# Feed-forward stage: token blocks built on demand, split point between plain and seven-product columns moved, start-up DMA queues and the planner's DMA model revised

A Trainium2 kernel in Tile, reviewed for correctness before it was run.

## The reference

~~~python
import jax, jax.numpy as jnp
from jax import lax
import numpy as np
D_MODEL = 1024
BATCH = 1
SEQ = 512
DEPTH = 1
RET_HEADS = 4
RET_HEAD_DIM = 128
RET_WIDTH = RET_HEADS * RET_HEAD_DIM
RET_CHUNK = 128
RET_ROPE_BASE = 10000.0
ATT_HEADS = 8
ATT_HEAD_DIM = 64
ATT_WIDTH = ATT_HEADS * ATT_HEAD_DIM
ATT_ROT_DIM = ATT_HEAD_DIM // 4
ATT_ROPE_BASE = 500000.0
MOBA_BLOCK = 256
MOBA_TOPK = 3
QUERY_BLOCK = 128
MIX_WIDTH = RET_WIDTH + ATT_WIDTH
IN_WIDTH = 4 * RET_WIDTH + 3 * ATT_WIDTH
FFN_DIM = 2816
NORM_EPS = 1e-6
kernel_name = "hybrid_retention_moba_macaron"
def _rms(x, w=None):
    xf = x.astype(jnp.float32)
    y = xf * lax.rsqrt(jnp.mean(xf * xf, axis=-1, keepdims=True) + NORM_EPS)
    if w is not None:
        y = y * w.astype(jnp.float32)
    return y.astype(x.dtype)
def _rope(x, theta, rot_dim):
    s = x.shape[1]
    half = rot_dim // 2
    inv_freq = theta ** (-jnp.arange(half, dtype=jnp.float32) * 2.0 / rot_dim)
    ang = jnp.arange(s, dtype=jnp.float32)[:, None] * inv_freq[None, :]
    cos = jnp.cos(ang)[None, :, None, :]
    sin = jnp.sin(ang)[None, :, None, :]
    xf = x.astype(jnp.float32)
    x1 = xf[..., :half]
    x2 = xf[..., half:rot_dim]
    out = jnp.concatenate([x1 * cos - x2 * sin, x2 * cos + x1 * sin, xf[..., rot_dim:]], axis=-1)
    return out.astype(x.dtype)
def _swiglu(h, w_gate, w_up, w_down):
    return (jax.nn.silu(h @ w_gate) * (h @ w_up)) @ w_down
def _retention(q, k, v):
    b, s, h, d = q.shape
    c = RET_CHUNK
    n = s // c
    log_g = jnp.log(1.0 - 2.0 ** (-5.0 - jnp.arange(h, dtype=jnp.float32)))
    i = jnp.arange(c, dtype=jnp.float32)
    diff = i[:, None] - i[None, :]
    inner_decay = jnp.where(diff[None] >= 0,
                            jnp.exp(jnp.maximum(diff, 0.0)[None] * log_g[:, None, None]), 0.0)
    q_decay = jnp.exp((i[None, :] + 1.0) * log_g[:, None])[None, :, :, None]
    k_decay = jnp.exp((c - 1.0 - i[None, :]) * log_g[:, None])[None, :, :, None]
    chunk_decay = jnp.exp(c * log_g)[None, :, None, None]
    def to_chunks(t):
        return t.reshape(b, n, c, h, d).transpose(1, 0, 3, 2, 4)
    def step(state, qkv):
        qc, kc, vc = qkv
        scores = jnp.einsum('bhid,bhjd->bhij', qc, kc) * inner_decay
        o = jnp.einsum('bhij,bhjd->bhid', scores, vc)
        o = o + jnp.einsum('bhid,bhde->bhie', qc, state) * q_decay
        state = state * chunk_decay + jnp.einsum('bhjd,bhje->bhde', kc * k_decay, vc)
        return state, o
    state0 = jnp.zeros((b, h, d, d), jnp.float32)
    _, o = lax.scan(step, state0, (to_chunks(q), to_chunks(k), to_chunks(v)))
    return o.transpose(1, 0, 3, 2, 4).reshape(b, s, h, d)
def _moba(q, k, v):
    b, s, h, dh = q.shape
    bs = MOBA_BLOCK
    qb = QUERY_BLOCK
    nb = -(-s // bs)
    pad = nb * bs - s
    nq = s // qb
    n_sel = min(MOBA_TOPK, nb)
    scale = dh ** -0.5
    qh = q.transpose(0, 2, 1, 3)
    kh = jnp.pad(k.transpose(0, 2, 1, 3), ((0, 0), (0, 0), (0, pad), (0, 0)))
    vh = jnp.pad(v.transpose(0, 2, 1, 3), ((0, 0), (0, 0), (0, pad), (0, 0)))
    k_blocks = kh.reshape(b, h, nb, bs, dh)
    v_blocks = vh.reshape(b, h, nb, bs, dh)
    k_mean = jnp.mean(k_blocks.astype(jnp.float32), axis=3)
    own = jnp.arange(s) // bs
    gate = jnp.einsum('bhsd,bhnd->bhsn', qh.astype(jnp.float32), k_mean)
    past = jnp.arange(nb)[None, :] < own[:, None]
    gate = jnp.where(past, gate, -jnp.inf)
    _, idx = lax.top_k(gate, n_sel)
    valid = idx < own[:, None]
    def blocks(t):
        t = t.reshape(b, h, nq, qb, *t.shape[3:])
        t = jnp.moveaxis(t, 2, 1)
        return t.reshape(b * nq, h, qb, *t.shape[4:])
    batch_id = jnp.repeat(jnp.arange(b), nq)
    qblk_id = jnp.tile(jnp.arange(nq), b)
    head_ix = jnp.arange(h)[:, None, None]
    def attend(args):
        qi, idx_i, valid_i, bi, ji = args
        kb = k_blocks[bi]
        vb = v_blocks[bi]
        k_sel = kb[head_ix, idx_i]
        v_sel = vb[head_ix, idx_i]
        own_blk = (ji * qb) // bs
        k_own = lax.dynamic_index_in_dim(kb, own_blk, axis=1, keepdims=False)
        v_own = lax.dynamic_index_in_dim(vb, own_blk, axis=1, keepdims=False)
        s_sel = jnp.einsum('hqd,hqnkd->hqnk', qi, k_sel).astype(jnp.float32) * scale
        s_sel = jnp.where(valid_i[..., None], s_sel, -jnp.inf)
        s_own = jnp.einsum('hqd,hkd->hqk', qi, k_own).astype(jnp.float32) * scale
        q_pos = ji * qb + jnp.arange(qb)
        k_pos = own_blk * bs + jnp.arange(bs)
        s_own = jnp.where(k_pos[None, None, :] <= q_pos[None, :, None], s_own, -jnp.inf)
        logits = jnp.concatenate([s_sel.reshape(h, qb, n_sel * bs), s_own], axis=-1)
        p = jax.nn.softmax(logits, axis=-1).astype(qi.dtype)
        p_sel = p[..., :n_sel * bs].reshape(h, qb, n_sel, bs)
        p_own = p[..., n_sel * bs:]
        return (jnp.einsum('hqnk,hqnkd->hqd', p_sel, v_sel)
                + jnp.einsum('hqk,hkd->hqd', p_own, v_own))
    out = lax.map(attend, (blocks(qh), blocks(idx), blocks(valid), batch_id, qblk_id))
    return out.reshape(b, nq, h, qb, dh).transpose(0, 1, 3, 2, 4).reshape(b, s, h * dh)
def setup_inputs(seed: int = 0) -> dict:
    key = jax.random.key(seed)
    ks = jax.random.split(key, 16)
    L = DEPTH
    def w(k, shape, fan_in):
        return jax.random.normal(k, shape, jnp.float32) * fan_in ** -0.5
    def gain(k, shape):
        return 1.0 + 0.02 * jax.random.normal(k, shape, jnp.float32)
    return {
        "x": jax.random.normal(ks[0], (BATCH, SEQ, D_MODEL), jnp.float32),
        "ffn1_norm_w": gain(ks[1], (L, D_MODEL)),
        "ffn1_w_gate": w(ks[2], (L, D_MODEL, FFN_DIM), D_MODEL),
        "ffn1_w_up": w(ks[3], (L, D_MODEL, FFN_DIM), D_MODEL),
        "ffn1_w_down": w(ks[4], (L, FFN_DIM, D_MODEL), FFN_DIM),
        "mix_norm_w": gain(ks[5], (L, D_MODEL)),
        "w_in": w(ks[6], (L, D_MODEL, IN_WIDTH), D_MODEL),
        "ret_out_beta": gain(ks[7], (L, RET_WIDTH)),
        "q_norm_w": gain(ks[8], (L, ATT_HEAD_DIM)),
        "k_norm_w": gain(ks[9], (L, ATT_HEAD_DIM)),
        "att_out_beta": gain(ks[10], (L, ATT_WIDTH)),
        "w_out": w(ks[11], (L, MIX_WIDTH, D_MODEL), MIX_WIDTH),
        "ffn2_norm_w": gain(ks[12], (L, D_MODEL)),
        "ffn2_w_gate": w(ks[13], (L, D_MODEL, FFN_DIM), D_MODEL),
        "ffn2_w_up": w(ks[14], (L, D_MODEL, FFN_DIM), D_MODEL),
        "ffn2_w_down": w(ks[15], (L, FFN_DIM, D_MODEL), FFN_DIM),
    }
def reference(x, ffn1_norm_w, ffn1_w_gate, ffn1_w_up, ffn1_w_down, mix_norm_w, w_in,
              ret_out_beta, q_norm_w, k_norm_w, att_out_beta, w_out,
              ffn2_norm_w, ffn2_w_gate, ffn2_w_up, ffn2_w_down):
    b, s, _ = x.shape
    R = RET_WIDTH
    A = ATT_WIDTH
    for l in range(DEPTH):
        x = x + 0.5 * _swiglu(_rms(x, ffn1_norm_w[l]), ffn1_w_gate[l], ffn1_w_up[l], ffn1_w_down[l])
        hn = _rms(x, mix_norm_w[l])
        proj = hn @ w_in[l]
        rq = proj[..., 0:R].reshape(b, s, RET_HEADS, RET_HEAD_DIM)
        rk = proj[..., R:2 * R].reshape(b, s, RET_HEADS, RET_HEAD_DIM)
        rv = proj[..., 2 * R:3 * R].reshape(b, s, RET_HEADS, RET_HEAD_DIM)
        rg = proj[..., 3 * R:4 * R]
        o0 = 4 * R
        aq = proj[..., o0:o0 + A].reshape(b, s, ATT_HEADS, ATT_HEAD_DIM)
        ak = proj[..., o0 + A:o0 + 2 * A].reshape(b, s, ATT_HEADS, ATT_HEAD_DIM)
        av = proj[..., o0 + 2 * A:o0 + 3 * A].reshape(b, s, ATT_HEADS, ATT_HEAD_DIM)
        rq = _rope(rq, RET_ROPE_BASE, RET_HEAD_DIM)
        rk = _rope(rk, RET_ROPE_BASE, RET_HEAD_DIM) * (RET_HEAD_DIM ** -0.5)
        ret = _retention(rq.astype(jnp.float32), rk.astype(jnp.float32), rv.astype(jnp.float32))
        ret = _rms(ret).reshape(b, s, R).astype(x.dtype)
        ret = ret * jax.nn.silu(rg) * ret_out_beta[l]
        aq = _rope(_rms(aq, q_norm_w[l]), ATT_ROPE_BASE, ATT_ROT_DIM)
        ak = _rope(_rms(ak, k_norm_w[l]), ATT_ROPE_BASE, ATT_ROT_DIM)
        att = _moba(aq, ak, av)
        att = _rms(att.reshape(b, s, ATT_HEADS, ATT_HEAD_DIM)).reshape(b, s, A) * att_out_beta[l]
        x = x + jnp.concatenate([ret, att], axis=-1) @ w_out[l]
        x = x + 0.5 * _swiglu(_rms(x, ffn2_norm_w[l]), ffn2_w_gate[l], ffn2_w_up[l], ffn2_w_down[l])
    return x
_drawn_inputs = setup_inputs
def setup_inputs(seed=0):
    import zlib
    import numpy as np
    out = dict(_drawn_inputs(seed))
    spreads = {}
    factors = {'ffn1_norm_w': 4.677,
     'ret_out_beta': 8.0,
     'q_norm_w': 5.873,
     'k_norm_w': 5.07,
     'att_out_beta': 4.955,
     'ffn2_norm_w': 8.0}
    for name, (base, spread) in spreads.items():
        noise = np.random.default_rng([zlib.crc32(name.encode()), seed]).standard_normal(out[name].shape)
        drawn = base * np.exp(spread * noise) if base else spread * noise
        out[name] = __import__('jax').numpy.asarray(drawn.astype(out[name].dtype))
    for name, factor in factors.items():
        out[name] = (out[name] * factor).astype(out[name].dtype)
    return out
~~~

## The kernel before

This version passed the check below.

Parts that the change does not touch are left out, as marked.

~~~python
import math
from contextlib import ExitStack
import concourse.bass as bass
import concourse.tile as tile
from concourse import mybir
from concourse._compat import with_exitstack
F32 = mybir.dt.float32
F32R = mybir.dt.float32r
BF16 = mybir.dt.bfloat16
AF = mybir.ActivationFunctionType
OP = mybir.AluOpType
S = 512
D = 1024
KB = 8
F = 2816
FB = 22
RH, RD = 4, 128
AH, AD = 8, 64
EPS = 1e-6
NT = S // 128
ORDER = [4, 0, 5, 1, 6, 2, 7, 3]
EARLY = 6
WARM = 8
EVEN = 6
HALF = (22 - EVEN) // 2
PLAIN = 10
EARLY_PARTS = 4
PAIRED = (22 - PLAIN) // 2
DELAYS = {
    "att norm 0": -1252, "att norm 1": 245, "att norm 2": -377, "att norm 3": -1320,
    "att out 0 0": -73, "att out 0 1": -287, "att out 1 0": -333, "att out 1 1": 71,
    "att out 2 0": -358, "att out 2 1": -145, "att out 3 0": -9, "att parts 0": -2592,
    "att parts 1": -1912, "att parts 2": -23, "att parts 3": -314, "att raw 0": 349,
    "att raw 1": -845, "att raw 2": -1954, "att rope 0": -79, "att rope 1": -982,
    "att scores 0 0 0": -69, "att scores 0 0 1": 345, "att scores 0 1 0": -809,
    "att scores 0 1 1": 6, "att scores 1 0 0": -275, "att scores 1 0 1": 138,
    "att scores 1 1 0": -35, "att scores 1 1 1": -318, "att scores 2 0 0": -681,
    "att scores 2 0 1": -689, "att scores 2 1 0": -2864, "att scores 2 1 1": -82,
    "att scores 3 0 0": 161, "att scores 3 0 1": -780, "att scores 3 1 0": -30,
    "att scores 3 1 1": -53, "gate 0": 227, "gate 1": 28, "gate 2": 1772, "gate 3": 406,
    "out 0": 82, "proj 0": 819, "proj 1": 292, "proj 11": -26, "proj 12": 156, "proj 13": 482,
    "proj 14": 279, "proj 15": 426, "proj 16": 131, "proj 18": 389, "proj 19": -141, "proj 2": 325,
    "proj 3": 143, "proj 4": 504, "proj 5": 679, "proj 6": 8, "proj 7": 162, "proj 8": 53,
    "proj 9": 42, "ret out 1": -203, "ret out 2": 171, "ret out 3": 80, "ret rope 0": -747,
    "ret rope 1": 30, "ret rope 3": 59, "ret scores 0": 229, "ret scores 1": -861,
    "ret scores 2": 36, "ret scores 3": 123, "values 0": 399, "values 1": 751,
}
PIECES = {0: 1, 1: 2, 2: 4, 4: 8}
class Plan:
    LAT = {"PE": {"PE": 0.0}, "ACT": {"PE": 275.0, "POOL": 215.0, "DVE": 145.0, "ACT": 145.0},
           "DVE": {"PE": 260.0, "POOL": 205.0, "DVE": 130.0, "ACT": 130.0},
           "POOL": {"PE": 260.0, "POOL": 105.0}, "DMA": {}}
    LAT_ANY = {"PE": 200.0, "ACT": 145.0, "DVE": 145.0, "POOL": 100.0, "DMA": 100.0}
    LAT_FREE, DMA_LAT, WINDOW = 290.0, 2000.0, 900
    class _Engine:
        def __init__(self, plan, name, real):
            self._p, self._n, self._r = plan, name, real
        def __getattr__(self, method):
            return lambda *a, **k: self._p._note(self._n, method, getattr(self._r, method), a, k)
    def __init__(self, tc):
        nc = tc.nc
        self.tc = tc
        for attr, name in (("tensor", "PE"), ("scalar", "ACT"), ("vector", "DVE"),
                           ("gpsimd", "POOL"), ("sync", "DMA")):
            setattr(self, attr, self._Engine(self, name, getattr(nc, attr)))
        self.ops, self.tiles, self.caps, self.hist = [], {}, {}, {}
        self.delay = 0
        self.part = ""
        self.after = None
        self.table = None
        self.table_users = []
    def tile(self, pool, shape, dtype, tag, bufs, stream=None):
        t = pool.tile(shape, dtype, name=tag, tag=tag, bufs=bufs)
        self.caps[tag] = bufs
        keys = [tag] if stream is None else [tag, stream[0]]
        if stream is not None:
            self.caps[stream[0]] = stream[1]
        self.tiles[t.name] = keys
        return t
    @staticmethod
# ... lines 81 to 84 left out
        if bass.MemoryType.PSUM in str(ap.space):
            return (0, 1 << 20, 0, 128)
        row = ap.ap[0][0]
        f0 = ap.offset - p0 * row
        f1 = f0 + 1 + sum(s * (n - 1) for s, n in ap.ap[1:])
        return (f0, f1, p0, p0 + pn)
    def _cost(self, eng, method, out, ins, kwargs):
        n = 1
        for _, k in out.ap[1:]:
            n *= k
        if eng == "POOL" and method == "dma_start":
            return 1100.0
        if eng == "DMA":
            chip = all(bass.MemoryType.DRAM not in str(a.space) for a in [out, *ins])
            return max(650.0 if chip else 480.0, out.nbytes() / 390.0)
        if eng == "PE":
            if method == "transpose":
                return 109.0
            if out.shape and str(ins[0].dtype).endswith("float32"):
                return max(4 * 107.0, n * 1.675)
            return max(107.0, n * 0.4167 + 13.3)
        psum = any(bass.MemoryType.PSUM in str(a.space) for a in ins)
        if eng == "ACT":
            big = max([n] + [self._free(a) for a in ins])
            extra = len(ins) - 1 + (kwargs.get("accum_out") is not None)
            return (50 if psum else 92) + big * 0.833 + 95 * extra
        if eng == "DVE":
            wide = sum(self._free(a) > 1 for a in ins)
            if wide < 2 and not psum and method in ("tensor_copy", "tensor_scalar", "memset"):
                return (128 if n == 1 else 68) + n * 0.521
            return (129 if method == "scalar_tensor_tensor" and psum else 68) + n * 1.042
        return 45 + n * 2.45
    @staticmethod
# ... lines 118 to 122 left out
    def _note(self, eng, method, fn, args, kwargs):
        aps = lambda xs: [x for x in xs if isinstance(x, bass.AP)]
        if "out" in kwargs:
            outs, rest = [kwargs["out"]], list(args)
        else:
            outs, rest = [args[0]], list(args[1:])
        ins = aps(rest) + aps(v for k, v in kwargs.items() if k not in ("out", "accum_out"))
        if kwargs.get("accum_out") is not None:
            outs.append(kwargs["accum_out"])
        i = len(self.ops)
        deps = set()
        tiles = set()
        for aps_, write in ((ins, False), (outs, True)):
            for ap in aps_:
                if ap.name in self.tiles:
                    tiles.add(ap.name)
                r = self._region(ap)
                for (q, w, j) in self.hist.get(ap.name, ()):
                    if (write or w) and j != i and q[0] < r[1] and r[0] < q[1] and q[2] < r[3] and r[2] < q[3]:
                        deps.add(j)
        for aps_, write in ((ins, False), (outs, True)):
            for ap in aps_:
                r = self._region(ap)
                h = self.hist.setdefault(ap.name, [])
                if write:
                    h[:] = [e for e in h if not (r[0] <= e[0][0] and e[0][1] <= r[1] and r[2] <= e[0][2] and e[0][3] <= r[3])]
                h.append((r, write, i))
        if eng == "ACT" and any(f in (AF.Ln, AF.Exp, AF.Silu) for f in args):
            if self.table is not None:
                deps.add(self.table)
            self.table_users.append(i)
        if self.after is not None:
            deps.add(self.after)
        cost = self._cost(eng, method, outs[0], ins, kwargs)
        shared = eng == "POOL" and method != "dma_start" or eng == "DVE" and sum(
            self._free(a) > 1 and bass.MemoryType.PSUM not in str(a.space) for a in ins) > 1
        self.ops.append([eng, cost, lambda: fn(*args, **kwargs), deps, tiles,
                         i + self.delay + DELAYS.get(self.part, 0), self.part, shared])
    def logs_and_exps(self):
        nc = self.tc.nc
        self.ops.append(["ACT", 1283.0, lambda: nc.scalar.preload_act_table_set("natural_log_exp_and_others"),
                         set(self.table_users), set(),
                         len(self.ops) + self.delay + DELAYS.get(self.part, 0), self.part, False])
        self.table = len(self.ops) - 1
        self.table_users = []
    def _order(self):
        import heapq
        ops, n = self.ops, len(self.ops)
        users = {}
        for i, o in enumerate(ops):
            for t in o[4]:
                users.setdefault(t, []).append(i)
        left = {t: len(u) for t, u in users.items()}
        succ = [[] for _ in range(n)]
        need = [0] * n
        for i, o in enumerate(ops):
            need[i] = len(o[3])
            for j in o[3]:
                succ[j].append(i)
        free = dict(self.caps)
        live = set()
        at = [0.0] * n
        engines = ("PE", "ACT", "DVE", "POOL", "DMA")
        ready = {e: [] for e in engines}
        busy = {e: 0.0 for e in engines}
        share = {"DVE": 0.0, "POOL": 0.0}
        for i in range(n):
            if not need[i]:
                heapq.heappush(ready[ops[i][0]], (ops[i][5], i))
        events, order, t = [], [], 0.0
        done, first, over = 0, 0, [False] * n
        while done < n:
            progress = True
            while progress:
                progress = False
                for e in engines:
                    if busy[e] > t:
                        continue
                    skipped, pick = [], None
                    while ready[e]:
                        p, i = heapq.heappop(ready[e])
                        if i > first + self.WINDOW:
                            heapq.heappush(ready[e], (p, i))
                            break
                        if at[i] <= t:
                            new = [x for x in ops[i][4] if x not in live]
                            want = {}
                            for x in new:
                                for k in self.tiles[x]:
                                    want[k] = want.get(k, 0) + 1
                            if all(free[k] >= v for k, v in want.items()):
                                pick = i
                                for x in new:
                                    live.add(x)
                                for k, v in want.items():
                                    free[k] -= v
                                break
                        skipped.append((p, i))
                    for s in skipped:
                        heapq.heappush(ready[e], s)
                    if pick is not None:
                        progress = True
                        order.append(pick)
                        busy[e] = t + ops[pick][1]
                        if ops[pick][7]:
                            other = "POOL" if e == "DVE" else "DVE"
                            busy[e] += max(0.0, share[other] - t)
                            share[e] = busy[e]
                        end = busy[e] + (self.DMA_LAT if e in ("DMA", "POOL") else 0.0)
                        heapq.heappush(events, (busy[e], -1))
                        heapq.heappush(events, (end, pick))
            if not events:
                raise RuntimeError(f"stuck at {t}: {len(order)} of {n}: {free}")
            t, i, *x = heapq.heappop(events)
            now = [(i, x)]
            while events and events[0][0] <= t:
                _, i, *x = heapq.heappop(events)
                now.append((i, x))
            for i, x in now:
                done += self._ended(i, x, t, free, over, left, events, succ, at, need, ready)
            while first < n and over[first]:
                first += 1
        return order, t
    def _ended(self, i, x, t, free, over, left, events, succ, at, need, ready):
        import heapq
        if i == -2:
            for k in self.tiles[x[0]]:
                free[k] += 1
        if i < 0:
            return 0
        ops = self.ops
        over[i] = True
        e = ops[i][0]
        for x in ops[i][4]:
            left[x] -= 1
            if not left[x]:
                heapq.heappush(events, (t + self.LAT_FREE, -2, x))
        for j in succ[i]:
            at[j] = max(at[j], t + self.LAT[e].get(ops[j][0], self.LAT_ANY[e]))
            need[j] -= 1
            if not need[j]:
                heapq.heappush(ready[ops[j][0]], (ops[j][5], j))
                if at[j] > t:
                    heapq.heappush(events, (at[j], -1))
        return 1
    def issue(self):
        order, _ = self._order()
        with self.tc.manual_schedule():
            for i in order:
                self.ops[i][2]()
@with_exitstack
def tile_layer(ctx: ExitStack, tc: tile.TileContext, x_t, cols_in, wg1, wu1, wd1, w_int, w_inn,
               w_o, wg2, wu2, wd2, ctab, rtab, atab, out):
    nc = Plan(tc)
    const = ctx.enter_context(tc.tile_pool(name="const", bufs=1))
    NS = 98
    sp = ctx.enter_context(tc.tile_pool(name="sp", bufs=NS))
    cp = ctx.enter_context(tc.tile_pool(name="cp", bufs=16))
    dp = ctx.enter_context(tc.tile_pool(name="dp", bufs=1, space=bass.MemoryType.DRAM))
    pp = ctx.enter_context(tc.tile_pool(name="pp", bufs=1, space=bass.MemoryType.PSUM))
    SLOTS = {"raw": 12, "sum": 4, "wh": 6, "wl": 6, "keep": 4, "row": 8, "block": 45}
    BANKS = {"p": 2, "s": 2, "t": 3, "o": 1, "a": 2, "b": 2, "c": 2}
    def slot(dt=F32, shape=(128, 512), use=None):
        return nc.tile(sp, list(shape), dt, "s", NS, use and (use, SLOTS[use]))
    def bank(tag):
        return nc.tile(pp, [128, 512], F32, "ps", 8, ("ps_" + tag, BANKS[tag]))
    def col(n):
        return nc.tile(cp, [128, n], F32, "c", 24)
    def f32(ap):
        return ap.bitcast(F32)
    cols = const.tile([128, 34], F32, name="cols")
    NW = [cols[:, 8 * i:8 * i + 8] for i in range(3)]
    BETA_R, BETA_A = cols[:, 24:28], cols[:, 28:32]
    QW, KW = cols[:, 32:33], cols[:, 33:34]
    ct = const.tile([128, 5, 128], F32, name="ct")
    IDENT, MASKT = ct[:, 0, :], ct[:, 1, :]
    cr = const.tile([128, 3, 128], F32R, name="cr")
    HEADM, ONES_R, ONES_D = (cr[:, i, :] for i in range(3))
    lnscale = const.tile([128, 1], F32, name="lnscale")
    nc.vector.memset(lnscale, math.log(AD ** -0.5))
    class Blocks:
        def __init__(self, tiles, each):
            self.tiles, self.each = tiles, each
        def __getitem__(self, at):
            n, k = divmod(at[1], self.each)
            return self.tiles[n][:, k]
    def split_w(src, shape, pieces=None):
        each = 512 // shape[2]
        raws, hs, ls = [], [], []
        for a in range(0, shape[1], each):
            n = min(each, shape[1] - a)
            tiles = slot(use="raw"), slot(F32R, use="wh"), slot(F32R, use="wl")
            raw, h, lo = (t[:, :n * shape[2]].rearrange("p (a b) -> p a b", a=n) for t in tiles)
            for x, to in zip((raw, h, lo), (raws, hs, ls)):
                to.append(x)
            if pieces is None:
                nc.sync.dma_start(raw, src[:, a:a + n])
                nc.scalar.activation(h, raw, AF.Copy)
                nc.vector.tensor_sub(lo, raw, f32(h))
        if pieces is not None:
            def piece(a):
                n, o = a.start // each, slice(a.start % each, a.start % each + a.stop - a.start)
                nc.sync.dma_start(raws[n][:, o], src[:, a])
                nc.scalar.activation(hs[n][:, o], raws[n][:, o], AF.Copy)
                nc.vector.tensor_sub(ls[n][:, o], raws[n][:, o], f32(hs[n][:, o]))
            pieces.append(piece)
        return Blocks(hs, each), Blocks(ls, each)
    def mm3(ps, wh, wl, xh, xl, start, stop):
        nc.tensor.matmul(ps, wh, xh, start=start, stop=False)
        nc.tensor.matmul(ps, wh, xl, start=False, stop=False)
        nc.tensor.matmul(ps, wl, xh, start=False, stop=stop)
    def split(src, n=512, h=None, lo=None, use=None):
        h = slot(F32R, use=use) if h is None else h
        lo = slot(F32R, use=use) if lo is None else lo
        nc.scalar.activation(h[:, :n], src, AF.Copy)
        nc.vector.tensor_sub(lo[:, :n], src, f32(h[:, :n]))
        return h, lo
    def mm2(m, x, tag="s"):
        ps = bank(tag)
        for i, part in enumerate(split(x)):
            nc.tensor.matmul(ps, m, part, start=i == 0, stop=i == 1)
        return ps
    def head_squares(sq):
        ps = bank("s")
        parts = split(sq)
        for i in range(NT):
            for n, part in enumerate(parts):
                nc.tensor.matmul(ps[:, 2 * i:2 * i + 2], part[:, 128 * i:128 * i + 128],
                                 HEADM[:, 0:128:64], start=n == 0, stop=n == 1)
        return ps[:, :2 * NT]
    def rsqrt(v, y=None, a=None, scale=1.0):
        y, a = (slot(), slot()) if y is None else (y, a)
        nc.scalar.activation(y, v, AF.Ln)
        nc.scalar.activation(y, y, AF.Exp, scale=-0.5, bias=0.0 if scale == 1.0 else lnscale)
        nc.scalar.activation(a, y, AF.Square)
        nc.vector.scalar_tensor_tensor(a, a, -0.5 / scale ** 2, v, op0=OP.mult, op1=OP.mult)
        nc.vector.scalar_tensor_tensor(a, a, 1.5, y, op0=OP.add, op1=OP.mult)
        return a
    class Stream:
        def __init__(self, nw):
            self.nw, self.parts, self.ssq = nw, {}, None
        def add(self, kb, x, delay=0):
            self.part(kb, x)
            self.square(x, delay)
        def part(self, kb, x):
            w = self.nw[:, kb:kb + 1]
            h, lo = slot(F32R), slot(F32R)
            nc.scalar.activation(h, x, AF.Copy, scale=w)
            nc.vector.scalar_tensor_tensor(lo, x, w, f32(h), op0=OP.mult, op1=OP.subtract)
            self.parts[kb] = h, lo
        def square(self, x, delay=0):
            nc.delay = delay
            sq = slot()
            nc.scalar.activation(sq, x, AF.Square)
            nc.delay = 0
            if self.ssq is None:
                self.ssq = sq
            else:
                nc.vector.tensor_add(self.ssq, self.ssq, sq)
        def stats(self, tag, tables=True):
            ps = mm2(ONES_D, self.ssq, tag)
            v = slot()
            if tables:
                nc.logs_and_exps()
            nc.vector.tensor_scalar(v, ps, EPS, None, op0=OP.add)
            self.v, self.r = v, rsqrt(v)
    def token_blocks(pairs, gates=None):
        res = [[] for _ in range(7)]
        gate = lambda q: setattr(nc, "after", gates and gates[min(q, len(gates) - 1)])
        def negative(n, src, bh, bl, o):
            nc.scalar.activation(bh[:, o], src, AF.Copy, scale=-1.0)
            nc.vector.scalar_tensor_tensor(bl[:, o], src, -1.0, f32(bh[:, o]), op0=OP.mult, op1=OP.subtract)
            res[n].append((bh[:, o], bl[:, o]))
        for q, (one, two) in enumerate(pairs):
            gate(q)
            if q % 2 == 0:
                bh, bl = slot(F32R, use="block"), slot(F32R, use="block")
            negative(0, one[:, :256], bh, bl, slice(256 * (q % 2), 256 * (q % 2) + 256))
        def two_blocks(n, t):
            h, lo = split(t, use="block")
            for i in range(2):
                res[n + i].append((h[:, 256 * i:256 * i + 256], lo[:, 256 * i:256 * i + 256]))
        for q, (one, two) in enumerate(pairs):
            gate(q)
            h, lo = slot(F32R, use="block"), slot(F32R, use="block")
            nc.scalar.activation(h[:, :256], two[:, :256], AF.Copy)
            nc.vector.tensor_sub(lo[:, :256], two[:, :256], f32(h[:, :256]))
            res[1].append((h[:, :256], lo[:, :256]))
            negative(2, two[:, 256:], h, lo, slice(256, 512))
        later = []
        for q, (one, two) in enumerate(pairs):
            gate(q)
            t = slot(use="block")
            nc.vector.tensor_sub(t[:, :256], one[:, 256:], one[:, :256])
            nc.vector.tensor_sub(t[:, 256:], two[:, 256:], t[:, :256])
            two_blocks(3, t)
            u = slot(use="block")
            nc.vector.tensor_sub(u[:, :256], one[:, 256:], two[:, 256:])
            nc.vector.tensor_sub(u[:, 256:], two[:, :256], t[:, 256:])
            later.append(u)
        for q, u in enumerate(later):
            gate(q)
            two_blocks(5, u)
        nc.after = None
        return res
    def strassen(load, units, moving, taken):
        r, us = {}, range(len(units))
        for i, j in ((1, 1), (1, 2), (2, 1), (2, 2)):
            r[i, j] = [slot(use="raw")[:, :128 * n] for n, _, _ in units]
            for u in us:
                load(nc.sync, r[i, j][u], u, i, j)
        s1 = [slot(use="sum")[:, :128 * n] for n, _, _ in units]
        s = [s1, s1, r[2, 1], r[1, 2]]
        for u in us:
            load(nc.sync, s1[u], u, 2, 1)
        for u in us:
            load(nc.gpsimd, s1[u], u, 2, 2)
        for u in us:
            load(nc.gpsimd, r[2, 1][u], u, 1, 1)
        banks, marks = {}, []
        def product(tag, w, block, said):
            start = tag not in banks
            if start:
                banks[tag] = bank(tag)
            p = banks[tag]
            marks.append(len(nc.ops) + 2)
            for u, (n, k0, col) in enumerate(units):
                h, lo = slot(F32R, use="wh")[:, :128 * n], slot(F32R, use="wl")[:, :128 * n]
                nc.scalar.activation(h, w[u], AF.Copy)
                nc.vector.tensor_sub(lo, w[u], f32(h))
                out = p[:, col:col + 256]
                for k in range(n):
                    o = slice(k * 128, k * 128 + 128)
                    xh, xl = moving[block][k0 + k]
                    for a, (ww, xx) in enumerate(((h, xh), (h, xl), (lo, xh))):
                        nc.tensor.matmul(out, ww[:, o], xx, start=start and u + k + a == 0,
                                         stop=k == n - 1 and a == 2, skip_group_check=True)
            taken(said, p)
        yield marks
# ... lines 462 to 494 left out
    def ffn(st, x, wg, wu, wd, nxt, was, first=None, last=False):
        hs = [None] * FB
        for fb in range(EVEN):
            pieces = [] if first and fb == 0 else None
            ws = [split_w(w[fb], (128, 8, 128), pieces) for w in (wg, wu)]
            ps = [bank("p"), bank("s")]
            if pieces:
                for kb in range(KB):
                    first(kb)
                    for (wh, wl), p, piece in zip(ws, ps, pieces):
                        if kb in PIECES:
                            piece(slice(kb, PIECES[kb]))
                        mm3(p, wh[:, kb], wl[:, kb], *st.parts[kb], kb == 0, kb == KB - 1)
            else:
                for (wh, wl), p in zip(ws, ps):
                    for kb in range(KB):
                        mm3(p, wh[:, kb], wl[:, kb], *st.parts[kb], kb == 0, kb == KB - 1)
            if fb == 0:
                if first:
                    nc.sync.dma_start(ct, ctab)
                    nc.scalar.activation(cr, ct[:, 2:5], AF.Copy)
                st.stats("t", first is not None)
            g, u = slot(), slot(use="row")
            nc.vector.tensor_mul(g, ps[0], st.r)
            nc.scalar.activation(g, g, AF.Silu)
            nc.vector.tensor_mul(u, ps[1], st.r)
            nc.vector.tensor_mul(g, g, u)
            hs[fb] = g
        pairs = []
        for q in range(4):
            two = []
            for kb in (q, q + 4):
                t = slot(use="block")
                nc.vector.scalar_tensor_tensor(t, x[kb], st.nw[:, kb:kb + 1], st.r,
                                               op0=OP.mult, op1=OP.mult)
                two.append(t)
            pairs.append(two)
        blocks = token_blocks(pairs)
        def hidden(one, two):
            def load(queue, t, m, i, j):
                more = {} if queue is nc.sync else {"accum_op": OP.add}
                queue.dma_start(t.rearrange("p (a b) -> p a b", a=4),
                                (wg, wu)[m][(one, two)[i - 1]][:, 4 * j - 4:4 * j], **more)
            rows = [[slot(use="row") for _ in range(2)] for _ in range(2)]
            keep = {}
            def add(i, j, p, old, op=OP.add):
                for m in range(2):
                    o = slice(256 * m, 256 * m + 256)
                    nc.vector.tensor_tensor(rows[i][m][:, 256 * j:256 * j + 256], p[:, o], old[:, o], op=op)
            def taken(what, p):
                if what in ("P1", "U2", "U3"):
                    keep[what] = slot(use="keep")
                    nc.scalar.activation(keep[what], p, AF.Copy, scale=1.0 if what == "U3" else -1.0)
                elif what == "P5":
                    keep[what] = p
                if what == "P2":
                    add(0, 0, p, keep["P1"])
                elif what == "U3":
                    add(1, 1, keep["P5"], keep["U3"])
                    g, u = (t[:, 256:] for t in rows[1])
                    nc.scalar.activation(g, g, AF.Silu)
                    hs[two] = slot()
                    nc.vector.tensor_mul(hs[two][:, 256:], g, u)
                elif what == "C21":
                    g = rows[1][0][:, :256]
                    nc.scalar.activation(g, p[:, :256], AF.Silu)
                    nc.vector.tensor_mul(hs[two][:, :256], p[:, 256:], g)
                elif what == "B":
                    add(0, 1, keep["U2"], p, OP.subtract)
                    g, u = rows[0]
                    nc.scalar.activation(g, g, AF.Silu)
                    hs[one] = slot()
                    nc.vector.tensor_mul(hs[one], g, u)
            return strassen(load, [(4, 0, 0), (4, 0, 256)], blocks, taken)
        marks = weave([lambda _, q=q: hidden(q, q + HALF) for q in range(EVEN, EVEN + HALF)])
        nc.after = marks[-1]
        for db in range(KB):
            x[db] = slot()
            nc.sync.dma_start(x[db], was[db])
        nc.after = None
        parts = []
        for fb in range(PLAIN):
            nc.after = marks[-2] if fb >= EARLY_PARTS else None
            parts.append(split(hs[fb]))
        nc.after = None
        for db in range(KB):
            wh, wl = split_w(wd[db, :, :PLAIN], (128, PLAIN, 128))
            p, y = bank("ps"[db % 2]), x[db]
            for fb in range(PLAIN):
                mm3(p, wh[:, fb], wl[:, fb], *parts[fb], fb == 0, fb == PLAIN - 1)
            nc.vector.scalar_tensor_tensor(y, p, 0.5, y, op0=OP.mult, op1=OP.add)
        units = [(n, k0, 0) for k0, n in ((k, min(4, PAIRED - k)) for k in range(0, PAIRED, 4))]
        blocks = token_blocks([(hs[PLAIN + k], hs[PLAIN + PAIRED + k]) for k in range(PAIRED)])
        def output(db):
            def load(queue, t, u, i, j):
                n, k0, _ = units[u]
                f = PLAIN + (j - 1) * PAIRED + k0
                more = {} if queue is nc.sync else {"accum_op": OP.add}
                queue.dma_start(t.rearrange("p (a b) -> p a b", a=n), wd[db + 4 * (i - 1), :, f:f + n], **more)
            def taken(what, p):
                i, j, sign = {"P1": (0, 0, -1), "P2": (0, 0, 1), "U2": (0, 1, -1), "B": (0, 1, -1),
                              "U3": (1, 1, 1), "P5": (1, 1, 1), "C21": (1, 0, 1)}[what]
                y, o = x[db + 4 * i], slice(256 * j, 256 * j + 256)
                nc.vector.scalar_tensor_tensor(y[:, o], p[:, :256], 0.5 * sign, y[:, o],
                                               op0=OP.mult, op1=OP.add)
                if last and what in ("P2", "B", "U3", "C21"):
                    nxt(db + 4 * i, y, o.start, o.stop)
                elif not last and what in ("B", "C21"):
                    nxt(db + 4 * i, y, 0, 512)
            return strassen(load, units, blocks, taken)
        weave([lambda _, db=db: output(db) for db in range(4)])
    idle = const.tile([128, 512], BF16, name="idle")
    nc.vector.memset(idle, 0.0)
    p = bank("o")
    for i in range(WARM):
        nc.tensor.matmul(p, idle[:, :128], idle, start=True, stop=True)
    x = []
    s1 = Stream(NW[0])
    def load_x(kb):
        t = slot()
        nc.sync.dma_start(t, x_t[kb])
        if kb == 0:
            nc.sync.dma_start(cols, cols_in)
        x.append(t)
        s1.add(kb, t, 80)
    s2 = Stream(NW[1])
    ffn(s1, x, wg1, wu1, wd1, lambda db, y, a, b: s2.add(db, y), x_t, load_x)
    saved, later = (dp.tile([KB, 128, S], F32, name=n) for n in ("saved", "later"))
    for kb in range(KB):
        nc.sync.dma_start(saved[kb], x[kb])
    s2.stats("s")
    V, R = s2.v, s2.r
    pt = bank("s")
    for t in range(NT):
        nc.tensor.transpose(pt[:, t * 128:(t + 1) * 128], R[:, t * 128:(t + 1) * 128], IDENT)
# ... lines 630 to 633 left out
    def proj(c):
        was, nc.part = nc.part, f"proj {c}"
        wh, wl = split_w(w_int[c], (128, 8, 128))
        p = bank("p")
        for kb in range(KB):
            xh, xl = s2.parts[kb]
            mm3(p, wh[:, kb], wl[:, kb], xh, xl, kb == 0, kb == KB - 1)
        nc.part = was
        return p
    rv, va = {}, {}
    def values(g):
        nc.part = f"values {g}"
        ps = [bank("t") for _ in range(3)] + [bank("o")]
        for c in range(4):
            wh, wl = split_w(w_inn[4 * g + c], (128, 2, 512))
            for a in range(2):
                kb = 2 * c + a
                xh, xl = s2.parts[kb]
                for t in range(NT):
                    ts = slice(t * 128, (t + 1) * 128)
                    nc.tensor.matmul(ps[t], xh[:, ts], wh[:, a], start=kb == 0, stop=False)
                    nc.tensor.matmul(ps[t], xh[:, ts], wl[:, a], start=False, stop=False)
                    nc.tensor.matmul(ps[t], xl[:, ts], wh[:, a], start=False, stop=kb == KB - 1)
        for t, p in enumerate(ps):
            if t % 2 == 0:
                rh, rl = slot(F32R, (128, 2, 256)), slot(F32R, (128, 2, 256))
            h, lo = rh[:, t % 2], rl[:, t % 2]
            src, sc = p[:, 256:512], rc2[:, t:t + 1]
            nc.scalar.activation(h, src, AF.Copy, scale=sc)
            nc.vector.scalar_tensor_tensor(lo, src, sc, f32(h), op0=OP.mult, op1=OP.subtract)
# ... lines 664 to 703 left out
    def ret_attend(h, qk):
# ... lines 705 to 710 left out
        for j in range(NT):
# ... lines 712 to 715 left out
            ad = nc.tile(sp, [128, 128], F32, "ad", 2)
# ... lines 717 to 745 left out
    def att_raw(pr):
# ... lines 747 to 764 left out
        return q, k, a
    def att_rope(b, two):
        nc.part = f"att rope {b}"
        c, t = slot(), slot()
# ... lines 769 to 775 left out
        for i, (x, at) in enumerate(rows):
            nc.sync.dma_start(x[at:at + 16], c[16 * i:16 * i + 16])
    def att_qk(pr, raw):
        nc.part = f"att parts {pr}"
        q, k, a = raw
# ... lines 781 to 876 left out
    s3 = Stream(NW[2])
    def out_proj(db, kbs, res):
        n = len(kbs)
        wh, wl = split_w(w_o[db, :, kbs[0]:kbs[0] + n], (128, n, 128))
# ... lines 881 to 928 left out
def kernel(**inputs):
# ... lines 930 to 967 left out
    args = [nc.dram_tensor(f"in_{n}_dram", v.shape, _mybir.dt.from_np(v.dtype), kind="ExternalInput").ap()
            for n, v in arrays.items()]
    args.append(nc.dram_tensor("out_0_dram", (KB, 128, S), _mybir.dt.float32, kind="ExternalOutput").ap())
# ... lines 971 to 976 left out
~~~

## The change

The change moves two more hidden column blocks of each feed-forward layer from plain three-pass matmuls to the seven-product scheme by lowering `EVEN` from 6 to 4. To keep TensorE from waiting, the seven moving-operand blocks are built by a `TokenBlocks` object the first time a product asks for each one, instead of all up front. The first weight pieces and the `cols` table are issued from the ScalarE queue so that they overlap with the `x` loads on the sync queue. The planner gets a cost for ScalarE-issued DMAs and a longer completion latency for GpSimd DMAs.

~~~diff
--- before.py
+++ after.py
@@ -20,9 +20,9 @@
 NT = S // 128
 ORDER = [4, 0, 5, 1, 6, 2, 7, 3]
 EARLY = 6
 WARM = 8
-EVEN = 6
+EVEN = 4
 HALF = (22 - EVEN) // 2
 PLAIN = 10
 EARLY_PARTS = 4
 PAIRED = (22 - PLAIN) // 2
@@ -50,9 +50,9 @@
     LAT = {"PE": {"PE": 0.0}, "ACT": {"PE": 275.0, "POOL": 215.0, "DVE": 145.0, "ACT": 145.0},
            "DVE": {"PE": 260.0, "POOL": 205.0, "DVE": 130.0, "ACT": 130.0},
            "POOL": {"PE": 260.0, "POOL": 105.0}, "DMA": {}}
     LAT_ANY = {"PE": 200.0, "ACT": 145.0, "DVE": 145.0, "POOL": 100.0, "DMA": 100.0}
-    LAT_FREE, DMA_LAT, WINDOW = 290.0, 2000.0, 900
+    LAT_FREE, DMA_LAT, WINDOW = 290.0, {"DMA": 2000.0, "POOL": 3000.0}, 900
     class _Engine:
         def __init__(self, plan, name, real):
             self._p, self._n, self._r = plan, name, real
         def __getattr__(self, method):
@@ -93,8 +93,10 @@
         for _, k in out.ap[1:]:
             n *= k
         if eng == "POOL" and method == "dma_start":
             return 1100.0
+        if eng == "ACT" and method == "dma_start":
+            return 450.0
         if eng == "DMA":
             chip = all(bass.MemoryType.DRAM not in str(a.space) for a in [out, *ins])
             return max(650.0 if chip else 480.0, out.nbytes() / 390.0)
         if eng == "PE":
@@ -156,14 +158,16 @@
         cost = self._cost(eng, method, outs[0], ins, kwargs)
         shared = eng == "POOL" and method != "dma_start" or eng == "DVE" and sum(
             self._free(a) > 1 and bass.MemoryType.PSUM not in str(a.space) for a in ins) > 1
         self.ops.append([eng, cost, lambda: fn(*args, **kwargs), deps, tiles,
-                         i + self.delay + DELAYS.get(self.part, 0), self.part, shared])
+                         i + self.delay + DELAYS.get(self.part, 0), self.part, shared,
+                         eng == "ACT" and method == "dma_start"])
     def logs_and_exps(self):
         nc = self.tc.nc
         self.ops.append(["ACT", 1283.0, lambda: nc.scalar.preload_act_table_set("natural_log_exp_and_others"),
                          set(self.table_users), set(),
-                         len(self.ops) + self.delay + DELAYS.get(self.part, 0), self.part, False])
+                         len(self.ops) + self.delay + DELAYS.get(self.part, 0), self.part, False,
+                         False])
         self.table = len(self.ops) - 1
         self.table_users = []
     def _order(self):
         import heapq
@@ -227,9 +231,9 @@
                         if ops[pick][7]:
                             other = "POOL" if e == "DVE" else "DVE"
                             busy[e] += max(0.0, share[other] - t)
                             share[e] = busy[e]
-                        end = busy[e] + (self.DMA_LAT if e in ("DMA", "POOL") else 0.0)
+                        end = busy[e] + self.DMA_LAT.get("DMA" if ops[pick][8] else e, 0.0)
                         heapq.heappush(events, (busy[e], -1))
                         heapq.heappush(events, (end, pick))
             if not events:
                 raise RuntimeError(f"stuck at {t}: {len(order)} of {n}: {free}")
@@ -305,9 +309,9 @@
             self.tiles, self.each = tiles, each
         def __getitem__(self, at):
             n, k = divmod(at[1], self.each)
             return self.tiles[n][:, k]
-    def split_w(src, shape, pieces=None):
+    def split_w(src, shape, pieces=None, by=None):
         each = 512 // shape[2]
         raws, hs, ls = [], [], []
         for a in range(0, shape[1], each):
             n = min(each, shape[1] - a)
@@ -316,14 +320,22 @@
             for x, to in zip((raw, h, lo), (raws, hs, ls)):
                 to.append(x)
             if pieces is None:
                 nc.sync.dma_start(raw, src[:, a:a + n])
-                nc.scalar.activation(h, raw, AF.Copy)
-                nc.vector.tensor_sub(lo, raw, f32(h))
+                if by == "copy":
+                    nc.vector.tensor_copy(h, raw)
+                else:
+                    nc.scalar.activation(h, raw, AF.Copy)
+                if by is None:
+                    nc.vector.tensor_sub(lo, raw, f32(h))
+                else:
+                    nc.scalar.activation(lo, f32(h), AF.Copy, scale=-1.0)
+                    nc.gpsimd.dma_start(lo, src[:, a:a + n], accum_op=OP.add)
         if pieces is not None:
             def piece(a):
                 n, o = a.start // each, slice(a.start % each, a.start % each + a.stop - a.start)
-                nc.sync.dma_start(raws[n][:, o], src[:, a])
+                queue = nc.scalar if a.start == 0 else nc.sync
+                queue.dma_start(raws[n][:, o], src[:, a])
                 nc.scalar.activation(hs[n][:, o], raws[n][:, o], AF.Copy)
                 nc.vector.tensor_sub(ls[n][:, o], raws[n][:, o], f32(hs[n][:, o]))
             pieces.append(piece)
         return Blocks(hs, each), Blocks(ls, each)
@@ -385,47 +397,52 @@
             if tables:
                 nc.logs_and_exps()
             nc.vector.tensor_scalar(v, ps, EPS, None, op0=OP.add)
             self.v, self.r = v, rsqrt(v)
-    def token_blocks(pairs, gates=None):
-        res = [[] for _ in range(7)]
-        gate = lambda q: setattr(nc, "after", gates and gates[min(q, len(gates) - 1)])
-        def negative(n, src, bh, bl, o):
-            nc.scalar.activation(bh[:, o], src, AF.Copy, scale=-1.0)
-            nc.vector.scalar_tensor_tensor(bl[:, o], src, -1.0, f32(bh[:, o]), op0=OP.mult, op1=OP.subtract)
-            res[n].append((bh[:, o], bl[:, o]))
-        for q, (one, two) in enumerate(pairs):
-            gate(q)
-            if q % 2 == 0:
-                bh, bl = slot(F32R, use="block"), slot(F32R, use="block")
-            negative(0, one[:, :256], bh, bl, slice(256 * (q % 2), 256 * (q % 2) + 256))
-        def two_blocks(n, t):
+    class TokenBlocks:
+        def __init__(self, pairs):
+            self.pairs, self.made, self.t, self.two = pairs, {}, [], []
+        def __getitem__(self, n):
+            if n not in self.made:
+                self.make(n)
+            return self.made[n]
+        def one(self, src, tiles, o, sign=1.0):
+            h, lo = (t[:, o:o + 256] for t in tiles)
+            if sign > 0:
+                nc.scalar.activation(h, src, AF.Copy)
+                nc.vector.tensor_sub(lo, src, f32(h))
+            else:
+                nc.scalar.activation(h, src, AF.Copy, scale=-1.0)
+                nc.vector.scalar_tensor_tensor(lo, src, -1.0, f32(h), op0=OP.mult, op1=OP.subtract)
+            return h, lo
+        def both(self, n, t):
             h, lo = split(t, use="block")
             for i in range(2):
-                res[n + i].append((h[:, 256 * i:256 * i + 256], lo[:, 256 * i:256 * i + 256]))
-        for q, (one, two) in enumerate(pairs):
-            gate(q)
-            h, lo = slot(F32R, use="block"), slot(F32R, use="block")
-            nc.scalar.activation(h[:, :256], two[:, :256], AF.Copy)
-            nc.vector.tensor_sub(lo[:, :256], two[:, :256], f32(h[:, :256]))
-            res[1].append((h[:, :256], lo[:, :256]))
-            negative(2, two[:, 256:], h, lo, slice(256, 512))
-        later = []
-        for q, (one, two) in enumerate(pairs):
-            gate(q)
-            t = slot(use="block")
-            nc.vector.tensor_sub(t[:, :256], one[:, 256:], one[:, :256])
-            nc.vector.tensor_sub(t[:, 256:], two[:, 256:], t[:, :256])
-            two_blocks(3, t)
-            u = slot(use="block")
-            nc.vector.tensor_sub(u[:, :256], one[:, 256:], two[:, 256:])
-            nc.vector.tensor_sub(u[:, 256:], two[:, :256], t[:, 256:])
-            later.append(u)
-        for q, u in enumerate(later):
-            gate(q)
-            two_blocks(5, u)
-        nc.after = None
-        return res
+                self.made.setdefault(n + i, []).append(tuple(x[:, 256 * i:256 * i + 256] for x in (h, lo)))
+        def make(self, n):
+            if n == 0:
+                self.made[0] = []
+                for q, (one, two) in enumerate(self.pairs):
+                    if q % 2 == 0:
+                        tiles = slot(F32R, use="block"), slot(F32R, use="block")
+                    self.made[0].append(self.one(one[:, :256], tiles, 256 * (q % 2), -1.0))
+            elif n in (1, 2):
+                if not self.two:
+                    self.two = [(slot(F32R, use="block"), slot(F32R, use="block")) for _ in self.pairs]
+                self.made[n] = [self.one(two[:, 256 * n - 256:256 * n], tiles, 256 * n - 256, 3.0 - 2 * n)
+                                for tiles, (one, two) in zip(self.two, self.pairs)]
+            elif n in (3, 4):
+                for one, two in self.pairs:
+                    t, u = slot(use="block"), slot(use="block")
+                    nc.vector.tensor_sub(t[:, :256], one[:, 256:], one[:, :256])
+                    nc.vector.tensor_sub(t[:, 256:], two[:, 256:], t[:, :256])
+                    self.both(3, t)
+                    nc.vector.tensor_sub(u[:, :256], one[:, 256:], two[:, 256:])
+                    nc.vector.tensor_sub(u[:, 256:], two[:, :256], t[:, 256:])
+                    self.t.append(u)
+            else:
+                for u in self.t:
+                    self.both(5, u)
     def strassen(load, units, moving, taken):
         r, us = {}, range(len(units))
         for i, j in ((1, 1), (1, 2), (2, 1), (2, 2)):
             r[i, j] = [slot(use="raw")[:, :128 * n] for n, _, _ in units]
@@ -528,9 +545,9 @@
                 nc.vector.scalar_tensor_tensor(t, x[kb], st.nw[:, kb:kb + 1], st.r,
                                                op0=OP.mult, op1=OP.mult)
                 two.append(t)
             pairs.append(two)
-        blocks = token_blocks(pairs)
+        blocks = TokenBlocks(pairs)
         def hidden(one, two):
             def load(queue, t, m, i, j):
                 more = {} if queue is nc.sync else {"accum_op": OP.add}
                 queue.dma_start(t.rearrange("p (a b) -> p a b", a=4),
@@ -583,9 +600,9 @@
             for fb in range(PLAIN):
                 mm3(p, wh[:, fb], wl[:, fb], *parts[fb], fb == 0, fb == PLAIN - 1)
             nc.vector.scalar_tensor_tensor(y, p, 0.5, y, op0=OP.mult, op1=OP.add)
         units = [(n, k0, 0) for k0, n in ((k, min(4, PAIRED - k)) for k in range(0, PAIRED, 4))]
-        blocks = token_blocks([(hs[PLAIN + k], hs[PLAIN + PAIRED + k]) for k in range(PAIRED)])
+        blocks = TokenBlocks([(hs[PLAIN + k], hs[PLAIN + PAIRED + k]) for k in range(PAIRED)])
         def output(db):
             def load(queue, t, u, i, j):
                 n, k0, _ = units[u]
                 f = PLAIN + (j - 1) * PAIRED + k0
@@ -613,9 +630,9 @@
     def load_x(kb):
         t = slot()
         nc.sync.dma_start(t, x_t[kb])
         if kb == 0:
-            nc.sync.dma_start(cols, cols_in)
+            nc.scalar.dma_start(cols, cols_in)
         x.append(t)
         s1.add(kb, t, 80)
     s2 = Stream(NW[1])
     ffn(s1, x, wg1, wu1, wd1, lambda db, y, a, b: s2.add(db, y), x_t, load_x)
~~~

## The check

The check is the build for the chip, then a run in the instruction-level simulator with its race detector on. The run must end, and the outputs must be finite and agree with the reference within bounds. The ways it can end:

A. it passes
B. a data race: two accesses to the same memory (SBUF, PSUM or DRAM) that nothing orders, a PSUM bank conflict among them
C. a semaphore race: a wait that different increments can meet, or an increment or clear that is not ordered with a wait and can change what the wait sees
D. deadlock or hang: instructions wait on each other for ever, whether the build finds the cycle, the simulator stops, or the run times out
E. NaN or inf turns up in an output or on the way
F. wrong values: finite, but they differ from the reference by more than the check allows
G. a read of memory that was never written or still holds another tile's data, or an access out of bounds
H. the build refuses the kernel: no space, an operand or instruction that the hardware rules do not allow, or a check of the builder such as low-precision accumulation
I. the chip stops the program with an error

## The review, before the run

**Coverage after `EVEN = 4`.** `HALF = (22 - 4) // 2 = 9`. The weave runs q = 4..12 with partners 13..21, so `hs[0..21]` is filled exactly once. `PLAIN = 10` reads `hs[0..9]`. `PAIRED = 6` reads `hs[10..15]` with `hs[16..21]`. `EARLY_PARTS = 4` now equals `EVEN`, so the ungated splits touch only plain columns.

**Block contents.** The new and old versions agree block by block:
- Block 0 is `-one[:, :256]`, with two q sharing a tile pair. Both 4 and 6 pairs are even.
- Blocks 1 and 2 come from `3.0 - 2 * n`, which is +1 and then -1, at offsets 0 and 256.
- `both(3, t)` fills 3 and 4, and `both(5, u)` fills 5 and 6, with the same subtractions as before.

**Order of demand.** `make(5)` needs `self.t`, which only `make(3)` or `make(4)` fills; asked first, it would end in a KeyError. The product order is partly left out. However, `taken("U3")` reads `keep["P5"]`, so P5 (block 3, T1) precedes U3 (block 5). C21 also follows, because it accumulates on U3. Safe.

**Half-written tiles.** `make(1)` writes columns 0..255 of each `self.two` tile and `make(2)` writes the rest much later. Each product reads only its own half, and the tile stays live through its last user. No unwritten bytes are read.

**Marks.** `marks.append(len(nc.ops) + 2)` used to name the first matmul. When a block is built inside the product, it names a block-building op instead. It is still a real op of that product. `marks[-1]` and `marks[-2]` come from the last products, whose blocks already exist, so the gates on the `x` reload and on `parts` are unchanged.

**Planner records.** Both visible `self.ops.append` calls now have nine fields, so `ops[pick][8]` is defined. `DMA_LAT.get(..., 0.0)` covers PE, ACT and DVE.

**ScalarE DMAs.** `queue.dma_start(raws[n][:, o], src[:, a])` and the `cols` load are plain fp32 copies without cast or accumulate, so a ScalarE issue is legal under the Trainium skill's DMA page. Tile orders both against their readers; the plan records the same regions. The `by` branches in `split_w` have no visible caller, so their accumulating DMA into an F32R tile never runs.

**Slots.** This is the place that deserves the least trust, because the planner is greedy and raises `stuck at` if it wedges.
- Hidden stage: 8 pair tiles + 4 + 8 + 4 t + 8 + 4 u + 8 = 44, under the cap of 45.
- Output stage: 6 + 12 persistent, then t, u and two sets of h/lo. The hidden stage's 28 lasting block tiles need no further block slots to finish, so they drain. That leaves 27 for t, u, h3 and h5 of six pairs. Even with every h made and no lo, that is 24, and three lo tiles fit. Each lo can then release its t or u. The finished state is 42.
- The shared limit of 98 is tighter than the stream caps together (85) plus `hs`, `x` and `parts`. End-of-hidden demand is the same as before the change, and start-of-hidden demand is lower: `hs` holds 4 instead of 6 and blocks appear later. Within the hidden stage, earlier ops keep lower priority numbers. A wedge is possible but has no new cause.

**Emission order and races.** The plan frees a tile only after all its users have ended, so the emitted order has a slot for every first write. Tile generates the waits. PSUM banks, `start` flags and the accumulating loads of `s1` and `r[2, 1]` are untouched.

**Numerics.** One more column pair per layer (nine, not eight) takes the seven-product route, with the same hi/lo splits. The added rounding is of the kind already accepted. With two key blocks and `n_sel = 2`, block selection cannot flip.

**Capacity.** Pool sizes are unchanged.

Chances: A 0.82, B 0.02, C 0.01, D 0.06, E 0.01, F 0.03, G 0.02, H 0.02, I 0.01.

Forecast: A

## The result

The version passed the check. It also gave the right result on a Trainium2 chip.

## Which parts matter

Each of these was run through the same check:

- the change without its part at lines 97 to 160 (from `if eng == "DMA":`) of the kernel before: was refused by the build ("IndexError: list index out of range /   line 986, in kernel: tile_layer(tc, *args) /   line 912, in tile_layer: nc.issue()")
- the change without its part at lines 309 to 321 (from `def split_w(src, shape, pieces=None):`) of the kernel before: passed the check

## Why

**Operation records and the planner.** `end = busy[e] + self.DMA_LAT.get("DMA" if ops[pick][8] else e, 0.0)` reads a ninth field of every record. Both places that append records now supply it: `_note` with `eng == "ACT" and method == "dma_start"`, and `logs_and_exps` with `False`. One run settles this. Without the part at lines 97 to 160, which holds the append in `_note`, the build stopped in `nc.issue()` with "IndexError: list index out of range". A reader of a new field needs every writer of the record to carry it.

**What the planner can and cannot break.** The latencies in `DMA_LAT` and the 450 ns cost change the order in which operations are emitted. `_order` emits an operation after all its recorded dependencies and takes a slot only when `free[k] >= v` holds. Each recorded dependency therefore points at something earlier in one global order, so these dependencies give the engines no cycle to fall into. Tile adds the semaphores itself, so a wrong latency would cost time, or at worst make the greedy planner raise `stuck at` in the build, not data (not run).

**Blocks built on demand.** `__getitem__` calls `make(n)` only `if n not in self.made`, so the second unit of a product and every later product reuse the block.

- `make(5)` iterates `self.t`, which `make(3)` or `make(4)` fills. `add(1, 1, keep["P5"], keep["U3"])` needs the P5 bank before U3 is handled, which agrees with block 3 being asked for first. The product order and the block each product uses are in lines left out. Asking for block 5 first would end in a KeyError at `return self.made[n]` (not run).
- `make(1)` and `make(2)` write the two halves of the tiles in `self.two`. Each returned pair is a slice `t[:, o:o + 256]`, so a matmul reads only a half already written. Returning the whole tile would hand the matmul the half not yet written as well, and 512 columns for a 256-column `out` (not run).
- The signs follow `3.0 - 2 * n`: +1 for block 1 and -1 for block 2, as in the old code. Exchanging them would give finite wrong values (not run).

**Column coverage.** With `EVEN = 4`, `HALF` is 9. The plain loop fills `hs[0..3]`, and `hidden(q, q + HALF)` fills 4..12 and 13..21. `PLAIN` reads 0..9 and the six output pairs read 10..15 with 16..21. Had `HALF` stayed a literal 8, `hs[12]` would have come from the partner of q = 4 and `hs[20]` and `hs[21]` would have stayed `None` (not run).

**Slots.** Built on demand, the hidden stage can hold 8 pair tiles, 4 for block 0, 8 in `self.two`, 8 for `t` and `u`, and 16 for blocks 3 to 6. That is 44 against the cap of 45. The output stage ends at 42 once its 12 `t` and `u` tiles are released; with all of them still held it would be 54, over the cap, so it relies on those releases. The total of 98 shared slots cannot be settled by the caps alone, because the caps sum to 85 and `hs`, `x` and `parts` come on top. The successful build settles it: the planner would have raised `stuck at` otherwise.

**ScalarE DMAs.** The `cols` load and the first weight pieces are plain copies. The `activation` that reads `raws[n][:, o]` has the piece's DMA among its dependencies, and Tile waits for its completion. Issuing the DMA from the same engine does not by itself make its data land before that engine's next instruction.

**The unused branch.** Without the part at lines 309 to 321, the check still passed. That version of `split_w` takes no `by`, so no call that the kernel makes passes one. The `accum_op` path into an F32R tile is never built, and the pass says nothing about whether it would work.

**Not settled.** No run shown isolates `TokenBlocks`, `EVEN` or the new latencies. Their safety rests on reading the code and on the pass of the whole version.

## On a chip

A simulator pass leaves open how DMAs from different queues overlap in real time, notably the accumulating loads: the Trainium skill's DMA page says that an accumulate reads its destination and writes it later with nothing holding the bytes in between, so only the completion wait protects them. In this case the chip run gave the right result; that the waits come from Tile rests on the printed code, which sets none by hand.

## The review in hindsight

The forecast was right. The deciding steps were counting the column split for `EVEN = 4`, matching the seven blocks one by one, inferring from `keep["P5"]` that block 3 is asked for before block 5, and bounding the hidden stage's block slots at 44 of 45. The line "Both visible `self.ops.append` calls now have nine fields" named the very condition whose removal the build refused. The remark that the `by` branches have "no visible caller" was confirmed by the run without them.

One step was looser than it reads: "A wedge is possible but has no new cause." The order of demand did change, which could be a new cause. Pair tiles and `u` tiles now wait for the product that asks for their block, so they can stay live alongside that stage's `raw`, `row` and `keep` tiles, where the old code recorded all block-building operations before the first product. The count was carried through for the `block` cap but not for the 98 shared slots. Only the build closed that point.

## What to carry to other kernels

When a record gains a field that a scheduler reads, check every place that appends such a record; here one append without the field stopped the build with an IndexError. When work is moved from up front to first use, check that each first use comes after what it is built from, and recount how many tiles can be live at once, against the per-stream cap and the shared total. When a change adds an optional path, look for its caller: a pass proves nothing about a branch that is never built.
